# A change to a kernel

A Trainium2 kernel in raw Bass. Each change is traced through the code before it is run; then its result is given, and at the end why.

## The inputs

From the reference program:

~~~python
D_MODEL = 1024
BATCH = 1
SEQ = 512
DEPTH = 1
D_CONV = 1024
CONV_K = 31
D_RNN = 1280
LRU_HEADS = 16
LRU_BLOCK = D_RNN // LRU_HEADS
LRU_CONV_K = 4
LRU_C = 8.0
D_FF = ((int(math.ceil(8 * D_MODEL / 3)) + 255) // 256) * 256
IN_SPLITS = (2 * D_CONV, D_RNN, D_RNN, D_MODEL, D_MODEL)
D_IN = sum(IN_SPLITS)
EPS = 1e-6
D_FF_2 = 2816
N_MOD = 9
GLA_HEADS = 4
GLA_DK = D_MODEL // 2
GLA_DV = D_MODEL
GLA_HK = GLA_DK // GLA_HEADS
GLA_HV = GLA_DV // GLA_HEADS
GLA_RANK = 16
GLA_TAU = 16.0
GLA_CHUNK = 64
FOX_HEADS = 16
FOX_HD = D_MODEL // FOX_HEADS
FOX_W = FOX_HEADS * FOX_HD
Q_BLOCK = 128
SPLITS = (GLA_DK, GLA_DK, GLA_DV, GLA_RANK, GLA_DV, FOX_W, FOX_W, FOX_W, FOX_HEADS, D_MODEL, D_MODEL)
IN_COLS = 2 * GLA_DK + 2 * GLA_DV + GLA_RANK + 3 * FOX_W + FOX_HEADS + 2 * D_MODEL
_drawn_inputs = setup_inputs
def setup_inputs(seed=0):
    out = dict(first_inputs(seed))
    for name, value in second_inputs(seed + 1).items():
        if name != "x":
            out[name + "_2"] = value
    return out
def setup_inputs(seed=0):
    import zlib
    import numpy as np
    out = dict(_drawn_inputs(seed))
    spreads = {}
    factors = {'norm1_g': 4.742,
     'b_in': 2.683,
     'conv_dw_b': 10.443,
     'conv_ln_g': 28.54,
     'conv_ln_b': 29.64,
     'conv_b_out': 20.989,
     'lru_conv_b': 3.307,
     'lru_ba': 29.467,
     'lru_bx': 25.29,
     'norm2_g': 11.569,
     'norm_f_g': 2.668,
     'g_post_2': 3.064,
     'b_a_2': 4.912,
     'b_f_2': 52.408,
     'g_gla_2': 64.879,
     'w_pb_2': 4.3}
    for name, (base, spread) in spreads.items():
        noise = np.random.default_rng([zlib.crc32(name.encode()), seed]).standard_normal(out[name].shape)
        drawn = base * np.exp(spread * noise) if base else spread * noise
        out[name] = __import__('jax').numpy.asarray(drawn.astype(out[name].dtype))
    for name, factor in factors.items():
        out[name] = (out[name] * factor).astype(out[name].dtype)
    return out
~~~

## The kernel

This version passes the check below. Parts that the changes do not touch are left out, as marked.

~~~python
from contextlib import ExitStack
import concourse.bass as bass
from concourse import mybir
F32 = mybir.dt.float32
F32R = mybir.dt.float32r
I32 = mybir.dt.int32
U8 = mybir.dt.uint8
ACT = mybir.ActivationFunctionType
ALU = mybir.AluOpType
AX_X = mybir.AxisListType.X
ds = bass.ds
P = 128
T = 512
D = 1024
KD = D // P
# ... lines 16 to 18 left out
TAPS, LTAPS = 31, 4
FF = 2816
FA, FB = 12, 10
PAD, LPAD = TAPS - 1, LTAPS - 1
EPS = 1e-6
GLA_HEADS, GLA_V = 4, 256
FOX_HEADS, FOX_HD = 16, 64
TAU = 16.0
UNITS = 4 * FOX_HEADS
RING, SRING, AHEAD = 8, 4, 3
# ... lines 29 to 32 left out
def make_plan():
# ... lines 34 to 40 left out
    for name, panels, tiles in order:
# ... lines 42 to 45 left out
    p, t, panels, tiles = plan["rv"]
# ... lines 47 to 51 left out
PLAN, NPANELS = make_plan()
# ... lines 53 to 55 left out
COLS = {}
# ... lines 57 to 65 left out
FILL_B = {}
# ... lines 67 to 79 left out
GLA_EXP += ["eo", "ao"] + [f"sq{_n}" for _n in range(4)] + [f"on{_n}" for _n in range(4)]
GLA_MM = [f"m{_l}" for _l in range(8)] + ["o0", "o1", "pv0", "pv1"]
GLA_CP = ["ms"] + [f"c{_l}" for _l in range(8)] + ["ao"]
def build(nc, stream, ada, xT, cols_d, consts_d, masks_d, wa2_d, out, spill_ga, spill_gb, spill_rv):
    ctx = ExitStack()
    with ctx:
        def sb(name, shape, dt=F32):
            return ctx.enter_context(nc.sbuf_tensor(name, shape, dt))
        def sem(name):
            return ctx.enter_context(nc.semaphore(name))
# ... lines 90 to 94 left out
        b_hi = sb("b_hi", [P, FA, T], F32R)
        b_lo = sb("b_lo", [P, FA, T], F32R)
# ... lines 97 to 101 left out
        G = sb("G", [P, G_END])
        sq = sb("sq", [P, 2, T])
# ... lines 104 to 106 left out
        ones = sb("ones", [P, P])
        masks = sb("masks", [P, 8, P], U8)
        small = sb("small", [P, 8, 16])
# ... lines 110 to 115 left out
        ident = consts[:, 0, :]
        tri = consts[:, 1, :]
        def col(name, k):
            at, n = COLS[name]
            return cols[:, at + k:at + k + 1] if isinstance(k, int) else cols[:, ds(k + at, 1)]
        def tiles(at, n):
            return G[:, at:at + n * T].rearrange("p (n t) -> p n t", t=T)
        X = tiles(X0, KD)
        U = G[:, 0:XR0].rearrange("p (n t) -> p n t", t=U_ST)
        XR = G[:, XR0:X0].rearrange("p (n t) -> p n t", t=X_ST)
        RG = tiles(X0, KR)
        R5 = tiles(S0, 5)
        GA = tiles(S0, KD)
        GB = tiles(XR0, KD)
        Y = tiles(0, KD)
        STG = [sq[:, 0, :], sq[:, 1, :]]
        ADA = G[:, 0:ADA_SLOTS * D].rearrange("p (n t) -> p n t", t=D)
        ADA_SUM = G[:, KD * T + 2 * D:KD * T + 3 * D]
        SIL = tiles(KD * T + 3 * D, 2)
        QK = tiles(0, 8)
        LA = tiles(8 * T, 4)
        VA = G[:, 12 * T:20 * T].rearrange("p (n t) -> p n t", t=D)
        B0 = X0 + KD * T
        BC, KC, EE, EB, KQ, AD = (G[:, B0 + i * T:B0 + (i + 1) * T] for i in range(6))
        QX = G[:, B0 + 6 * T:B0 + 6 * T + 6 * P]
        AO = G[:, B0 + 6 * T + 6 * P:B0 + 6 * T + 12 * P]
        ON = G[:, B0 + 9 * T:B0 + 11 * T].rearrange("p (n t) -> p n t", t=GLA_V)
        LT = tiles(B0, 5)
        wa2 = G[0:16, B0 + 5 * T:B0 + 6 * T]
        RESET, LOW = sq[:, 0, :], sq[:, 1, :]
        E2 = [KC, EE]
        ONH = G[:, 0:8 * T].rearrange("p (h t e) -> p h t e", h=GLA_HEADS, e=GLA_V)
# ... lines 148 to 161 stand in the diff
        bank = [ctx.enter_context(nc.psum_tensor(f"bank{i}", [P, T], F32)) for i in range(6)]
        pair = ctx.enter_context(nc.psum_tensor("bank6", [P, 2 * T], F32))
        bank += [pair[:, 0:T], pair[:, T:2 * T]]
        ADA_ACC = pair[:, :]
        AUX, BCAST = bank[4], bank[5]
        A5 = [G[:, S0 + j * T:S0 + (j + 1) * T] for j in (6, 7, 8)] + [XR[:, KR, LPAD:X_ST], a5[:, :]]
        IG = [AUX[:, :], BCAST[:, :], G[:, S0 + 5 * T:S0 + 6 * T], sq[:, 0, :], sq[:, 1, :]]
# ... lines 169 to 177 left out
        ld_c, ld_m, ld_w2, ld_ga, ld_gb, ld_x2 = (sem(f"ld_{n}") for n in ("c", "m", "w2", "ga", "gb", "x2"))
# ... lines 179 to 206 left out
        gla_exp = sem("gla_exp")
        gla_mm = sem("gla_mm")
        gla_cp = sem("gla_cp")
        fox_nf, fox_s, fox_m, fox_p, fox_t, fox_pt, fox_o, fox_out = (
# ... lines 211 to 214 left out
        f_split, ld_f = sem("f_split"), sem("ld_f")
        ld_r, r_silu = sem("ld_r"), sem("r_silu")
        r_prod = sem("r_prod")
        oa_t = sem("oa_t")
        ld_v = sem("ld_v")
        class Steps:
            def __init__(self, eng, s):
                self.eng, self.s, self.n, self.i, self.per = eng, s, 0, None, 0
            def next(self, ins):
                self.n += 1
                ins.then_inc(self.s, 1)
                self.eng.wait_ge(self.s, self.n if self.i is None else self.i * self.per + self.n)
            def behind(self, ins):
                self.n += 1
                ins.then_inc(self.s, 1)
# ... lines 230 to 243 left out
        def bank_of(name, j):
            return bank[(PLAN[name][1] + j) % 4]
        def evac_of(name, j):
            return evac[(PLAN[name][1] + j) % 4]
# ... lines 248 to 288 left out
        def _(pool):
# ... lines 290 to 306 left out
            def add_up(norm, k):
                pool.wait_ge(sq_ready, 8 * norm + k + 1)
                if k == 1:
                    pool.tensor_tensor(SQ_ACC, sq[:, 0, :], sq[:, 1, :], ALU.add).then_inc(sq_summed, 2)
                else:
                    pool.wait_ge(sq_summed, 8 * norm + k)
                    pool.tensor_tensor(SQ_ACC, SQ_ACC, sq[:, k % 2, :], ALU.add).then_inc(sq_summed, 1)
            pool.wait_ge(const_ready, 1)
            at = 0
            for norm, stage, K in (("n1", "win", 0), ("n2", "mix", KD), ("post1", "dn2b", FB), ("pre2", "qka", 0),
                                   ("post2", "wout", KD),
                                   ("pre3", "gu3a", 0), ("post3", "dn3b", FB)):
                if K:
                    for k in range(1, KD - 1):
                        to = min(PLAN[stage][0] + ((k + 1) * K - 1) // 4 + 1 + AHEAD, NPANELS)
                        low_run(at, to)
                        add_up(NORM[norm], k)
                        at = to
                else:
                    to = PLAN[stage][0] + (AHEAD if at else 0)
# ... lines 327 to 329 left out
                    at = to
                if stage == "win":
                    for k, to in zip(range(1, KD - 1), (32, 42, 52, 62, PLAN["ga"][0] + 6, PLAN["gb"][0] - 5)):
                        low_run(at, to)
                        at = to
# ... lines 335 to 341 left out
        def _(act):
            own = Steps(act, achain)
            def split(name, i, s):
# ... lines 345 to 350 left out
                act.activation(whi[:, p % SRING, :], raw[:, p % RING, :], ACT.Copy).then_inc(hi_done, 1)
# ... lines 352 to 354 left out
            def square(norm, k, value):
                if 8 * norm + k - 1 > 0:
                    act.wait_ge(sq_summed, 8 * norm + k - 1)
                act.activation(sq[:, k % 2, :], value, ACT.Square).then_inc(sq_ready, 1)
            def pair_square(k, value, where=SQ8):
                act.activation(where[:, k, :], value, ACT.Square).then_inc(sq_ready, 1)
            def round_a(fill, val, shift=None, name=None):
                for k in range(KD):
# ... lines 363 to 365 left out
                    if shift is None:
                        act.activation(a_hi[:, k, :], tmp[:, k % 2, :], ACT.Copy).then_inc(a_hi_w, 1)
# ... lines 368 to 379 left out
            def gates_turn(name, i, begun=0):
                for pr in range(2):
# ... lines 382 to 384 left out
                    act.activation(SIL[:, pr, :], bank_of(name, 2 * pr)[:, :], ACT.Silu)\
                       .then_inc(evac_of(name, 2 * pr), 1)
                    wide_tick(name, i, 2 * pr + 1)
                    wait_evac(act, name, i, 2 * pr + 1)
                    act.activation(b_hi[:, ds(i * 2 + pr, 1), :].rearrange("p a t -> p (a t)"), tmp[:, pr, :],
                                   ACT.Copy).then_inc(b_hi_w, 1)
            def ffn_down(name, K, norm, copy):
                for m in range(KD):
                    packed_tick(name, m, K)
                    if copy:
                        wait_used(act, name, 0, ((m + 1) * K - 1) // 4)
                        act.activation(Y[:, m, :], bank_of(name, m)[:, :], ACT.Copy).then_inc(evac_of(name, m), 1)
# ... lines 397 to 416 left out
            act.activation(lru_t[:, 1, :], lru_t[:, 0, :], ACT.Exp, scale=-1.0).then_inc(lam_e, 1)
            act.activation(small[:, 7, 0:8], cols[:, COLS["c_2"][0]:COLS["c_2"][0] + 8], ACT.Silu).then_inc(silc, 1)
# ... lines 419 to 440 left out
            def lru_gates(half):
                name = f"gates{half}"
                for o in range(10):
# ... lines 444 to 451 left out
                    act.activation(IG[m] if w else R5[:, m, :], bank_of(name, o)[:, :], ACT.Sigmoid,
                                   bias=col("lru_bx" if w else "lru_ba", n)).then_inc(evac_of(name, o), 1)
            def lru_decay(half, some):
                for m in some:
# ... lines 456 to 459 left out
                    act.activation(A5[m], R5[:, m, :], ACT.Exp, scale=lru_c[:, 0, n:n + 1]).then_inc(achain, 1)
                    own.n += 1
                    act.wait_ge(achain, own.n)
                    act.activation(R5[:, m, :], R5[:, m, :], ACT.Tanh, scale=lru_c[:, 1, n:n + 1]).then_inc(decay, 1)
# ... lines 464 to 467 left out
            def first_gate(i, j):
# ... lines 469 to 474 left out
                act.activation(STG[m % 2], bank_of("ga", j)[:, :], ACT.Sigmoid, bias=col("b_in", 36 + m))\
                   .then_inc(evac_of("ga", j), 1)
                wait_evac(act, "ga", i, j)
                act.dma_start(spill_ga[:, m, :], STG[m % 2]).then_inc(stage_out[m % 2], 16)
            def second_gate(i, j):
# ... lines 480 to 482 left out
                act.activation(GB[:, m, :], bank_of("gb", j)[:, :], ACT.Sigmoid, bias=col("b_in", 44 + m))\
                   .then_inc(evac_of("gb", j), 1)
# ... lines 485 to 537 left out
            for m in range(KD + 1):
                if m < KD:
                    tick("convo", 0, 2 * m)
                if m:
                    act.wait_ge(b_val, m)
                    act.activation(b_hi[:, m - 1, :], tmp[:, (m - 1) % 2, :], ACT.Copy).then_inc(b_hi_w, 1)
# ... lines 544 to 555 left out
            for t in range(8):
                wide_tick("qka", t // 4, t % 4, 4 if t == 0 else 0)
                wait_used(act, "qka", t // 4, 4 + t % 4)
                act.activation(QK[:, t % 4 * 2 + t // 4, :], bank_of("qka", t)[:, :], ACT.Copy,
                               scale=float(P) ** -0.5 if t < 4 else 1.0).then_inc(evac_of("qka", t), 1)
# ... lines 561 to 563 left out
            act.activation(LOW[0:16, :], AUX[0:16, :], ACT.Copy).then_inc(low_out, 1)
            act.activation(LOW[32:48, :], AUX[32:48, :], ACT.Identity, bias=cols[32:48, COLS["b_f_2"][0]:NCOLS])\
               .then_inc(low_out, 1)
            def softplus_step(func, scale, bias):
                for h in range(5):
                    rows = slice(0, P) if h < 4 else slice(32, 48)
                    src = LT[rows, h, :] if func != ACT.Abs else (LA[rows, h, :] if h < 4 else LOW[rows, :])
                    if func == ACT.Ln:
                        act.activation(LT[rows, h, :], src, func, scale=scale, bias=bias).then_inc(la_ln, 1)
                    else:
                        own.next(act.activation(LT[rows, h, :], src, func, scale=scale))
            for i in range(2):
                for s in range(8):
                    tick("va", i, s, 1)
                    if i == 0 and s < GLA_HEADS:
                        act.wait_ge(la_psum, s + 1)
                        act.activation(LA[:, s, :], bank[4 + s][:, :], ACT.Identity, bias=col("b_a_2", s)).then_inc(la_z, 1)
                    if i == 0 and s == 4:
                        act.wait_ge(la_z, GLA_HEADS)
                        act.wait_ge(low_out, 2)
                        softplus_step(ACT.Abs, 1.0, 0.0)
                    if i == 0 and s == 6:
                        softplus_step(ACT.Exp, -1.0, 0.0)
                    if i == 1 and s == 2:
                        softplus_step(ACT.Ln, 1.0, 1.0)
                wait_used(act, "va", i, 7)
                for t in range(4):
                    act.activation(VA[:, t, i * SOME:(i + 1) * SOME], bank_of("va", t)[:, :], ACT.Copy)\
# ... lines 592 to 597 stand in the diff
                def wait_mm(what):
                    act.wait_ge(gla_mm, i * len(GLA_MM) + (GLA_MM.index(what) + 2))
                def keep_rows(t):
                    wait_used(act, "rv", i, 7 if t < 4 else 2 * t + 1)
                    act.wait_ge(rows_out[t % 2], i * 64 + 16 * (t // 2 + 1))
                    act.activation(tmp[:, t % 2, :], bank_of("rv", t)[:, :], ACT.Copy).then_inc(evac_of("rv", t), 1)
                    wait_evac(act, "rv", i, t)
                    place = i * 4 + (t if t < 4 else 12 + t)
                    act.dma_start(spill_rv[:, ds(place, 1), :].rearrange("p a t -> p (a t)"), tmp[:, t % 2, :])\
                       .then_inc(rows_out[t % 2], 16)
                for label in GLA_EXP:
                    kind, arg = label[:2], int(label[2:] or 0)
                    if kind == "eb":
                        wait_in("bc")
                        ins = act.activation(EB, BC, ACT.Exp, scale=1 / TAU)
                    elif kind in ("ef", "es"):
                        wait_in(f"d{arg}")
                        m = P >> arg
                        half = slice(0, m) if kind == "ef" else slice(m, 2 * m)
                        v = E2[arg % 2].rearrange("p (n m) -> p n m", m=2 * m)[:, :, half]
                        ins = act.activation(v, v, ACT.Exp, scale=-1 / TAU if kind == "ef" else 1 / TAU)
                    elif kind == "eo":
                        keep_rows(4)
                        wait_in("do")
                        ins = act.activation(E2[0], E2[0], ACT.Exp, scale=1 / TAU)
                    elif kind == "ao":
# ... lines 624 to 629 left out
                        ins = act.activation(AO[:, 3 * P:6 * P], bank[7][:, 0:3 * P], ACT.Copy)
                    else:
                        out_ps = bank[4 + arg // 2][:, arg % 2 * GLA_V:(arg % 2 + 1) * GLA_V]
                        if kind == "sq":
                            wait_mm(f"pv{arg // 2}")
                            ins = act.activation(ON[:, arg, :], out_ps, ACT.Square, accum_out=small[:, 5, arg:arg + 1])
                        else:
                            wait_in("y")
                            ins = act.activation(ONH[:, ds(i, 1), arg, :].rearrange("p a e -> p (a e)"), out_ps, ACT.Copy,
                                                 scale=small[:, 6, arg:arg + 1])
                    ins.then_inc(gla_exp, 1)
# ... lines 641 to 643 left out
                            keep_rows(2 * arg - 9)
                        tick("rv", i, 2 * arg - 2)
            for j in range(2):
                act.wait_ge(rows_out[j], 16 * (4 * GLA_HEADS + 1))
            for dst, at, landed in ((R2, 0, ld_r), (VB, 8, ld_v)):
                for g in range(2):
                    act.dma_start(dst[:, :, g * SOME:(g + 1) * SOME], spill_rv[:, at + 4 * g:at + 4 * g + 4, :])\
# ... lines 651 to 658 stand in the diff
                act.wait_ge(fox_t, u + 1)
                act.activation(PR[:, u % 2, 0:n], bank[6 + u % 2][:, 0:n], ACT.Exp,
                               bias=small[:, 6, u % 4:u % 4 + 1], accum_out=small[:, 5, u % 4:u % 4 + 1])\
                   .then_inc(fox_p, 1)
            for j in range(2):
                tick("qkb", 0, 2 * j)
                keep_qk(j)
# ... lines 666 to 668 left out
            tick("qkb", 0, 4, 1)
            act.wait_ge(r_prod, 2 * GLA_HEADS)
            fox_exp(0)
            fox_exp(1)
            for m in range(KD):
                act.wait_ge(b_val, KD + m + 1)
                act.activation(b_hi[:, m, :], tmp[:, m % 2, :], ACT.Copy).then_inc(b_hi_w, 1)
                if m % 2 and m < 7:
                    tick("qkb", 0, 5 + m // 2, 1)
                if m == 5:
                    keep_qk(2)
            for u in range(UNITS + 1):
                if 2 <= u < UNITS:
                    fox_exp(u)
                if u:
# ... lines 684 to 687 left out
                    act.activation(PT[:, w % 2, 0:n], bank[4 + w % 2][:, 0:n], ACT.Copy).then_inc(fox_pt, 1)
                if u == 1:
                    keep_qk(3)
                if u < UNITS - 16:
                    if u % 2 == 0:
                        tick("qkb", 0, 8 + u // 2, 1)
                elif u < UNITS and u % 4 < 3:
                    v = u - (UNITS - 16)
                    tick("pa", 0, 3 * (v // 4) + v % 4, 1)
                if u > 8 and u % 8 in (1, 3) and u // 8 < 7:
# ... lines 698 to 705 stand in the diff
                if m % 2:
                    tick("pa", 0, 12 + m // 2, 1)
            act.wait_ge(ld_ga, 32)
            act.wait_ge(ld_gb, 32)
            for m in range(KD + 1):
                if m < KD:
                    act.activation(GA2[:, m, :], GA2[:, m, :], ACT.Sigmoid).then_inc(gate2, 1)
                    act.activation(gb2(m), gb2(m), ACT.Sigmoid).then_inc(gate2, 1)
                    tick("pb", 0, 2 * m)
                if m:
                    act.wait_ge(b_val, 2 * KD + m)
                    act.activation(b_hi[:, m - 1, :], tmp[:, (m - 1) % 2, :], ACT.Copy).then_inc(b_hi_w, 1)
            for m in range(KD):
                tick("wout", 0, 2 * m)
                wait_used(act, "wout", 0, 2 * m + 1)
                act.activation(Y[:, m, :], bank_of("wout", m)[:, :], ACT.Copy).then_inc(evac_of("wout", m), 1)
# ... lines 722 to 729 left out
        def _(pe):
            def panel(name, i, s, ks, out_ps, ops, first, last, q0=0, done=True, ready=None):
# ... lines 732 to 734 left out
                for q, k in enumerate(ks):
                    if ready:
                        pe.wait_ge(ready[0], ready[1] + k + 1)
                    c = slice((q0 + q) * P, (q0 + q + 1) * P)
# ... lines 739 to 747 left out
            OPA, OPB = (a_hi, a_lo), (b_hi, b_lo)
            def tile8(name, i, j, ops, ready, fill, wait_ops):
                bank_free(name, i, j)
                for h in range(2):
                    if wait_ops:
                        pe.wait_ge(ready, fill + 4 * h + 4)
                    panel(name, i, 2 * j + h, range(4 * h, 4 * h + 4), bank_of(name, j)[:, :], ops, h == 0, h == 1)
# ... lines 755 to 758 left out
            def wide_turn(name, i, ops, ready, fill, halves=(0, 1), beside=None):
                for h in halves:
                    for j in range(4):
                        if h == 0:
                            bank_free(name, i, j)
                        panel(name, i, 4 * h + j, range(4 * h, 4 * h + 4), bank_of(name, j)[:, :], ops, h == 0, h == 1,
# ... lines 765 to 767 left out
            def first_turn(name, ops, ready, fill, beside=None):
                for k in range(2):
                    for j in range(4):
                        if k == 0:
                            bank_free(name, 0, j)
                        panel(name, 0, j, (k,), bank_of(name, j)[:, :], ops, k == 0, False, q0=k, done=False,
# ... lines 774 to 918 left out
            def row_panel(name, i, k, ops):
# ... lines 920 to 922 left out
                for j in range(4):
                    if k == 0:
                        bank_free(name, i, j)
                    c = slice(j * P, (j + 1) * P)
                    out_ps = bank_of(name, j)[:, :]
# ... lines 928 to 938 left out
            for h in range(GLA_HEADS):
# ... lines 940 to 944 left out
            pe.wait_ge(la_z, GLA_HEADS)
            with pe.Fori(0, GLA_HEADS) as i:
# ... lines 947 to 961 left out
                for c in range(4):
                    cc = slice(c * P, (c + 1) * P)
                    mm = pe.matmul(bank[6][:, cc], KC[:, cc], q_h[:, cc], start=True, stop=True)
                mm.then_inc(gla_mm, 1)
                for l in range(1, 8):
# ... lines 967 to 969 left out
                    for c in range(4):
                        cc = slice(c * P, (c + 1) * P)
# ... lines 972 to 985 left out
                    out_ps = bank[4 + t // 2][:, t % 2 * GLA_V:(t % 2 + 1) * GLA_V]
                    for j in range(t + 1):
                        a = AD[:, t * P:(t + 1) * P] if j == t else AO[:, place[j, t] * P:(place[j, t] + 1) * P]
                        mm = pe.matmul(out_ps, a, VA[:, j, ds(i * GLA_V, GLA_V)], start=j == 0, stop=j == t)
                    if t % 2:
                        mm.then_inc(gla_mm, 1)
# ... lines 992 to 1008 stand in the diff
                    bank_free("qkb", 0, j)
                panel("qkb", 0, q // 2, (k, k + 1), bank_of("qkb", j)[:, :], OPA, k == 0, k == 6, q0=k % 4,
                      done=q % 2 == 1)
            def pa_panel(p):
                if p % 2 == 0:
                    bank_free("pa", 0, p // 2)
                half = p % 2
                panel("pa", 0, p, range(4 * half, 4 * half + 4), bank_of("pa", p // 2)[:, :], OPB, half == 0, half == 1)
            for j in range(2):
                tile8("qkb", 0, j, OPA, opa, fill, False)
            pe.wait_ge(gla_exp, GLA_HEADS * len(GLA_EXP) + 1)
# ... lines 1020 to 1023 left out
            pe.wait_ge(r_prod, 2 * GLA_HEADS)
            for m in range(KD):
                if m >= 2:
                    pe.wait_ge(b_val, KD + m - 1)
                for t in range(4):
                    mm = pe.transpose(bank[4 + m % 2][:, t * P:(t + 1) * P],
                                      ONH[:, m // 2, t, m % 2 * P:(m % 2 + 1) * P], ident)
# ... lines 1031 to 1034 left out
            for u in range(UNITS):
# ... lines 1036 to 1040 left out
                for j in range(t + 1):
                    c = slice(j * P, (j + 1) * P)
                    mm = pe.transpose(bank[4 + u % 2][:, c], PR[:, u % 2, c], ident)
# ... lines 1044 to 1053 left out
                for j in range(t + 1):
                    mm = pe.matmul(bank[4 + u % 2][:, 0:FOX_HD], PT[:, u % 2, j * P:(j + 1) * P],
                                   VB[:, j, h * FOX_HD:(h + 1) * FOX_HD], start=j == 0, stop=j == t)
                mm.then_inc(fox_o, 1)
            pe.wait_ge(fox_out, UNITS + 2)
            for m in range(KD):
                if m >= 2:
                    pe.wait_ge(opa, FILL_A["ob"] + m - 1)
                for t in range(4):
                    mm = pe.transpose(bank[6 + m % 2][:, t * P:(t + 1) * P], OB[:, t, m * P:(m + 1) * P], ident)
# ... lines 1064 to 1078 left out
        def _(dve):
# ... lines 1080 to 1086 left out
            def rsqrt(value, n, scale, out=None):
# ... lines 1088 to 1096 left out
                ins = dve.scalar_tensor_tensor(out=y, in0=a, scalar=1.875, in1=y, op0=ALU.add, op1=ALU.mult)
                if out is None:
                    own.next(ins)
                else:
                    ins.then_inc(out, 1)
# ... lines 1102 to 1107 left out
            def lo_a(fill, k, shift=None):
                dve.wait_ge(a_hi_w, FILL_A[fill] + k + 1)
                if shift is None:
                    ins = dve.tensor_tensor(a_lo[:, k, :], tmp[:, k % 2, :], a_hi[:, k, :].bitcast(F32), ALU.subtract)
                else:
                    ins = dve.scalar_tensor_tensor(out=a_lo[:, k, :], in0=tmp[:, k % 2, :], scalar=shift(k),
                                                   in1=a_hi[:, k, :].bitcast(F32), op0=ALU.add, op1=ALU.subtract)
                ins.then_inc(opa, 1)
# ... lines 1116 to 1125 left out
            def ada_block(i, mod0, s):
# ... lines 1127 to 1129 left out
                if s == 0:
                    ins = dve.tensor_scalar(ADA_ACC, ADA[:, slot, :], c, None, ALU.mult)
                else:
                    ins = dve.scalar_tensor_tensor(out=ADA_SUM if s == 7 else ADA_ACC, in0=ADA[:, slot, :], scalar=c,
                                                   in1=ADA_ACC, op0=ALU.mult, op1=ALU.add)
                ins.then_inc(ada_used, 1)
                dve.wait_ge(ada_used, i * 8 + (8 * mod0 + s + 1 + ADA_SLOTS))
            def gate_pair(name, i, pr, at):
                wait_evac(dve, name, i, 2 * pr)
                wait_used(dve, name, i, 5 + 2 * pr)
                dve.wait_ge(opb, i * 2 + (at + pr - 1))
                dve.tensor_tensor(tmp[:, pr, :], SIL[:, pr, :], bank_of(name, 2 * pr + 1)[:, :], ALU.mult)\
                   .then_inc(evac_of(name, 2 * pr + 1), 1)
                dve.wait_ge(b_hi_w, i * 2 + (at + pr + 1))
# ... lines 1144 to 1156 left out
            def ffn(n, with_ada):
                for half, K in (("a", FA), ("b", FB)):
# ... lines 1159 to 1161 left out
                    at = FILL_B[f"ffn{n}{half}"]
# ... lines 1163 to 1191 left out
                    for m in range(KD):
# ... lines 1193 to 1198 left out
                        dve.tensor_tensor(acc[:, m, :], acc[:, m, :], bank_of(name, m)[:, :], ALU.add)\
                           .then_inc(evac_of(name, m), 1)
            dve.memset(ones[:, :], 1.0).then_inc(vchain, 1)
            own.n += 1
            dve.wait_ge(vchain, 1)
            for s, n in ((lo_done, RING), (used, SRING), (ada_used, ADA_SLOTS)):
                dve.memset(small[:, 4, 0:1], 0.0).then_inc(s, n)
                dve.wait_ge(s, n)
            for s in evac:
                dve.memset(small[:, 4, 0:1], 0.0).then_inc(s, 1)
                dve.wait_ge(s, 1)
            dve.memset(small[:, 5, 0:1], 0.0).then_inc(const_ready, 1)
# ... lines 1211 to 1213 left out
            for j in range(4):
                dve.wait_ge(sq_ready, 2 * j + 2)
                dve.tensor_tensor(SQ_FIRST[:, 2 * j, :], SQ_FIRST[:, 2 * j, :], SQ_FIRST[:, 2 * j + 1, :], ALU.add).then_inc(pair_ready, 1)
# ... lines 1217 to 1242 left out
            def conv_taps(m, lo, hi):
                dst = U[:, m, PAD:U_ST]
                even, odd = bank[6][:, :], bank[7][:, :]
                for k in range(lo, hi):
                    src, wk = U[:, m + 1, k:k + T], col("conv_dw_w", 8 * k + m)
                    acc = odd if k % 2 else even
                    if k == 0:
                        ins = dve.tensor_scalar(acc, src, wk, col("conv_dw_b", m), ALU.mult, ALU.add)
                    elif k == 1:
                        ins = dve.tensor_scalar(acc, src, wk, None, ALU.mult)
                    else:
                        ins = dve.scalar_tensor_tensor(out=tmp[:, 0, :] if k == TAPS - 2 else acc, in0=src, scalar=wk,
                                                       in1=acc, op0=ALU.mult, op1=ALU.add)
                    own.behind(ins)
                    if k == TAPS - 1:
                        own.all()
                        dve.tensor_tensor(dst, even, tmp[:, 0, :], ALU.add).then_inc(conv_done, 1)
# ... lines 1260 to 1264 left out
            for m in range(KD):
                i, j = m // 2, m % 2
                dve.wait_ge(evac[2 * j + 1], i + 2)
                dve.scalar_tensor_tensor(out=U[:, m + 1, PAD:U_ST], in0=bank[2 * j][:, :], scalar=col("b_in", 2 * m),
                                         in1=R5[:, j, :], op0=ALU.add, op1=ALU.mult).then_inc(evac[2 * j], 1)
# ... lines 1270 to 1273 left out
            def lru_conv(m):
                wait_evac(dve, "win", 0, 16 + m)
                dst, acc = XR[:, m, LPAD:X_ST], bank[6 + m % 2][:, :]
                for k in range(LTAPS):
                    src = XR[:, m + 1, k:k + T]
                    if k == 0:
                        ins = dve.tensor_scalar(acc, src, col("lru_conv_w", m), col("lru_conv_b", m), ALU.mult, ALU.add)
                    else:
                        ins = dve.scalar_tensor_tensor(out=dst if k == LTAPS - 1 else acc, in0=src,
# ... lines 1283 to 1285 left out
                dve.tensor_copy(b_hi[:, m, :], dst).then_inc(b_hi_w, 1)
                dve.wait_ge(b_hi_w, m + 1)
                dve.tensor_tensor(b_lo[:, m, :], dst, b_hi[:, m, :].bitcast(F32), ALU.subtract).then_inc(opb, 1)
# ... lines 1289 to 1293 left out
            def lru_variance(half):
                for m in range(5):
# ... lines 1296 to 1299 left out
                    dve.scalar_tensor_tensor(out=R5[:, m, :], in0=SQUARED, scalar=1.0, in1=R5[:, m, :],
                                             op0=ALU.add, op1=ALU.mult).then_inc(var_ready, 1)
                dve.wait_ge(var_ready, 5 * half + 5)
            def lru_scan(half):
                for m in range(5):
# ... lines 1305 to 1312 left out
                    dve.tensor_copy(b_hi[:, n, :], RG[:, n, :]).then_inc(b_hi_w, 1)
# ... lines 1314 to 1328 left out
            def gate_recurrent(m):
                wait_used(dve, "lruo", 0, ((m + 1) * KR - 1) // 4)
                wait_evac(dve, "gb", m // 4, m % 4)
                dve.tensor_tensor(GB[:, m, :], bank_of("lruo", m)[:, :], GB[:, m, :], ALU.mult)\
                   .then_inc(evac_of("lruo", m), 1)
            gate_recurrent(0)
            dve.wait_ge(mean_summed, 1)
            dve.tensor_scalar(small[:, 1, 0:4], AUX[:, 0:4], 1.0 / D, None, ALU.mult).then_inc(st_ready, 1)
# ... lines 1337 to 1361 left out
            for m in range(KD + 1):
                if m < KD:
# ... lines 1364 to 1366 left out
                    dve.scalar_tensor_tensor(out=tmp[:, m % 2, :], in0=bank_of("convo", m)[:, :], scalar=col("conv_b_out", m),
                                             in1=GA[:, m, :], op0=ALU.add, op1=ALU.mult).then_inc(evac_of("convo", m), 1)
                    wait_evac(dve, "convo", 0, m)
                    wait_evac(dve, "lruo", 0, m)
                    dve.tensor_tensor(tmp[:, m % 2, :], tmp[:, m % 2, :], GB[:, m, :], ALU.add).then_inc(b_val, 1)
                if m:
                    dve.wait_ge(b_hi_w, FILL_B["mix"] + m)
                    dve.tensor_tensor(b_lo[:, m - 1, :], tmp[:, (m - 1) % 2, :], b_hi[:, m - 1, :].bitcast(F32),
# ... lines 1375 to 1377 left out
            for m in range(KD):
                wait_used(dve, "mix", 0, 2 * m + 1)
                dve.tensor_tensor(X[:, m, :], X[:, m, :], bank_of("mix", m)[:, :], ALU.add)\
                   .then_inc(evac_of("mix", m), 1)
# ... lines 1382 to 1386 left out
            r1, sum2, r12 = (small[:, r, 0:4] for r in (4, 6, 5))
            rsqrt(sums[:, :, 0], 4, 1.0 / D)
            own.next(dve.tensor_copy(r1, small[:, 1, 0:4]))
# ... lines 1390 to 1392 left out
            dve.tensor_tensor(r12, r1, small[:, 1, 0:4], ALU.mult).then_inc(st_ready, 2)
# ... lines 1394 to 1401 left out
            def residual(b):
                for k in range(KD + 1):
                    if k < KD:
                        ins = dve.scalar_tensor_tensor(out=Y[:, k, :], in0=Y[:, k, :], scalar=derived[:, 3 + b, k:k + 1],
                                                       in1=BCAST[:, :], op0=ALU.mult, op1=ALU.mult)
                        if k:
                            own.behind(ins)
                        else:
                            own.n += 1
                            ins.then_inc(vchain, 1)
                    else:
                        own.all()
                    if k:
                        dve.tensor_tensor(X[:, k - 1, :], X[:, k - 1, :], Y[:, k - 1, :], ALU.add).then_inc(x_ready, 1)
# ... lines 1416 to 1424 left out
            for s, n in ((gla_in, 1), (gla_cp, 1), (fox_out, 2), (fox_t, 2), (fox_o, 2), (fox_pt, 2), (fox_p, 2)):
                dve.memset(small[:, 4, 0:1], 0.0).then_inc(s, n)
                dve.wait_ge(s, n)
            for s, n in ((gla_exp, 1), (gla_mm, 1), (rows_out[0], 16), (rows_out[1], 16)):
                dve.memset(small[:, 4, 0:1], 0.0).then_inc(s, n)
                dve.wait_ge(s, n)
            for h in range(GLA_HEADS):
                dve.wait_ge(la_ln, h + 1)
                own.next(dve.scalar_tensor_tensor(out=LA[:, h, :], in0=LA[:, h, :], scalar=0.0, in1=LT[:, h, :],
                                                  op0=ALU.min, op1=ALU.subtract))
            f_log, f_sum = LOW[32:48, :], LT[32:48, 4, :]
            dve.wait_ge(la_ln, 5)
            own.next(dve.scalar_tensor_tensor(out=f_log, in0=f_log, scalar=0.0, in1=f_sum, op0=ALU.min,
                                              op1=ALU.subtract))
            own.next(dve.tensor_tensor_scan(f_sum, ones[32:48, 0:1].to_broadcast([16, T]), f_log, 0.0, ALU.mult, ALU.add))
# ... lines 1440 to 1447 stand in the diff
                    assert GLA_IN[made[0]] == label, (GLA_IN[made[0]], label)
                    made[0] += 1
                    ins.then_inc(gla_in, 1)
                    dve.wait_ge(gla_in, i * len(GLA_IN) + (made[0] + 1))
                def copy(label, ins):
                    assert GLA_CP[copied[0]] == label, (GLA_CP[copied[0]], label)
                    copied[0] += 1
                    ins.then_inc(gla_cp, 1)
# ... lines 1456 to 1469 left out
                def level(l):
                    wait_mm(f"m{l}")
                    dve.memset(small[:, 4, 1:2], 0.0)
# ... lines 1473 to 1476 left out
                give("bc", dve.tensor_tensor_scan(BC, RESET, LA[:, ds(i, 1), :].rearrange("p a t -> p (a t)"), 0.0,
                                                  ALU.mult, ALU.add))
# ... lines 1479 to 1498 left out
                for n, (at, c) in enumerate(((0, 1), (3, 2), (5, 3))):
                    give(f"x{n}", dve.tensor_tensor(QX[:, at * P:(at + 1) * P], q_h[:, c * P:(c + 1) * P],
                                                    EB[:, c * P:(c + 1) * P], ALU.mult))
                for n, (at, src, c) in enumerate(((4, 5, 2), (1, 3, 1), (2, 4, 1))):
                    give(f"x{n + 3}", dve.tensor_scalar(QX[:, at * P:(at + 1) * P], QX[:, src * P:(src + 1) * P],
# ... lines 1504 to 1506 left out
                wait_mm("o0")
                copy("ao", dve.tensor_copy(AO[:, 0:3 * P], bank[6][:, 0:3 * P]))
                wait_exp("sq3")
                own.begin(i, RSQRT_STEPS)
                rsqrt(small[:, 5, 0:4], 4, 1.0 / GLA_V)
                own.end(GLA_HEADS)
# ... lines 1513 to 1522 stand in the diff
                dve.wait_ge(fox_s, u + 1)
                own.next(dve.tensor_tensor(s_ps[:, t * P:(t + 1) * P], s_ps[:, t * P:(t + 1) * P], tri, ALU.add))
                dve.tensor_reduce(small[:, 6, t:t + 1], s_ps[:, 0:(t + 1) * P], AX_X, ALU.max, negate=True)\
                   .then_inc(fox_m, 1)
# ... lines 1527 to 1533 stand in the diff
                dve.wait_ge(gla_exp, GLA_HEADS * len(GLA_EXP) + 1)
                for g in range(2):
# ... lines 1536 to 1541 stand in the diff
                dve.wait_ge(rows_out[j], 16 * (4 * GLA_HEADS + 1))
            for m in range(KD + 1):
                if m < KD:
                    dve.wait_ge(oa_t, m + 1)
                    if m >= 2:
                        dve.wait_ge(opb, FILL_B["oa"] + m - 1)
                    dve.tensor_scalar(tmp[:, m % 2, :], bank[4 + m % 2][:, :], col("g_gla_2", m), None, ALU.mult)\
                       .then_inc(b_val, 1)
                if m:
                    dve.wait_ge(b_hi_w, FILL_B["oa"] + m)
                    dve.tensor_tensor(b_lo[:, m - 1, :], tmp[:, (m - 1) % 2, :], b_hi[:, m - 1, :].bitcast(F32),
                                      ALU.subtract).then_inc(opb, 1)
            beside = [UNITS - 16 + u for u in (1, 4, 6, 9, 12, 14)]
            for u in range(UNITS):
# ... lines 1556 to 1561 left out
                own.next(dve.reciprocal(small[:, 1, u % 2:u % 2 + 1], small[:, 5, t:t + 1]))
                dve.tensor_scalar(OB[:, t, h * FOX_HD:(h + 1) * FOX_HD], bank[4 + u % 2][:, 0:FOX_HD],
                                  small[:, 1, u % 2:u % 2 + 1], None, ALU.mult).then_inc(fox_out, 1)
# ... lines 1565 to 1573 left out
            for m in range(KD + 1):
                if m < KD:
                    dve.wait_ge(gate2, 2 * m + 2)
                    wait_evac(dve, "pa", 0, m)
                    own.next(dve.tensor_tensor(GA2[:, m, :], pa_out(m), GA2[:, m, :], ALU.mult))
                    wait_used(dve, "pb", 0, 2 * m + 1)
                    dve.wait_ge(opb, FILL_B["merged"] + m - 1)
                    dve.tensor_tensor(tmp[:, m % 2, :], bank_of("pb", m)[:, :], gb2(m), ALU.mult)\
                       .then_inc(evac_of("pb", m), 1)
                    wait_evac(dve, "pb", 0, m)
                    dve.tensor_tensor(tmp[:, m % 2, :], tmp[:, m % 2, :], GA2[:, m, :], ALU.add).then_inc(b_val, 1)
                if m:
                    dve.wait_ge(b_hi_w, FILL_B["merged"] + m)
                    dve.tensor_tensor(b_lo[:, m - 1, :], tmp[:, (m - 1) % 2, :], b_hi[:, m - 1, :].bitcast(F32),
# ... lines 1588 to 1596 left out
def lay_panels(w):
    import numpy as np
    K, N = w.shape
# ... lines 1600 to 1603 left out
def lay_rows(w):
    K, N = w.shape
# ... lines 1606 to 1609 left out
def alternate(a, b):
    import numpy as np
    K, N = a.shape
# ... lines 1613 to 1630 left out
def kernel(**inputs):
# ... lines 1632 to 1648 left out
    at = np.cumsum([0, 512, 512, 1024, 16, 1024, 1024, 1024, 1024, 16, 1024, 1024])
# ... lines 1650 to 1690 left out
    args.append(nc.dram_tensor("spill_rv", (P, 4 * KD, T), F32, kind="Internal").ap())
# ... lines 1692 to 1695 left out
~~~

## The check

Each version is built for the chip and then run in the instruction-level simulator with its race detector on. The run must end, and the outputs must be finite and agree with the reference within bounds. A version can fail by a data race, a semaphore race, a deadlock, NaN or inf, wrong values, a read of memory that it has not written, or a refusal by the build. The simulator fills memory that was never written with NaN and refuses most reads of bytes that still belong to an earlier tile.

## Change 1, to the kernel above

~~~diff
--- before.py
+++ after.py
@@ -148,14 +148,16 @@
         R2 = G[:, B0:B0 + 8 * T].rearrange("p (n t) -> p n t", t=D)
         VB = VA
         OB = G[:, 0:8 * T].rearrange("p (n t) -> p n t", t=D)
-        QF = tiles(8 * T, 4)
         PR, PT = tiles(B0, 2), tiles(B0 + 2 * T, 2)
-        FHL, FLO, NFH, ONES_R = b_lo[:, 9, :], b_lo[32:48, 10, :], b_hi[:, 8:10, :], b_lo[:, 8, 0:P]
-        GA2, PA7 = tiles(12 * T, KD), tiles(B0 + 4 * T, 7)
+        FHL, FLO = b_lo[:, 9, :], b_lo[32:48, 10, :]
+        GA2, GB2 = tiles(12 * T, KD), tiles(B0, KD)
+        QH = [tiles(8 * T, 4)[:, 0:2, :], tiles(B0 + 4 * T, 4)[:, 0:2, :]]
+        KH = [tiles(8 * T, 4)[:, 2:4, :], tiles(B0 + 4 * T, 4)[:, 2:4, :]]
+        ROWS, FROWS = [slice(0, 64), slice(64, 128)], [slice(64, 96), slice(32, 64)]
         def gb2(m):
-            return QF[:, m, :] if m < 4 else tiles(B0, 4)[:, m - 4, :]
+            return GB2[:, (m + 4) % 8, :]
         def pa_out(m):
-            return PA7[:, m, :] if m < 7 else sq[:, 0, :]
+            return tiles(B0 + 8 * T, 3)[:, m, :] if m < 3 else tiles(8 * T, 4)[:, m - 3, :] if m < 7 else sq[:, 0, :]
         assert B0 + 11 * T <= G_END and 20 * T <= X0
         SQ8, PAIRS, SQ_FIRST = tiles(8 * T, KD), tiles(16 * T, 4), tiles(S0, KD)
         SQ_ACC = tmp[:, 1, :]
@@ -592,6 +594,8 @@
                        .then_inc(evac_of("va", t), 1)
             act.wait_ge(f_split, 1)
             act.dma_start(FHL[48:64, :].bitcast(F32), FLO.bitcast(F32)).then_inc(ld_f, 16)
+            act.dma_start(FHL[64:80, :].bitcast(F32), FHL[32:48, :].bitcast(F32)).then_inc(ld_f, 16)
+            act.dma_start(FHL[80:96, :].bitcast(F32), FLO.bitcast(F32)).then_inc(ld_f, 16)
             with act.Fori(0, GLA_HEADS) as i:
                 def wait_in(what):
                     act.wait_ge(gla_in, i * len(GLA_IN) + (GLA_IN.index(what) + 2))
@@ -651,8 +655,11 @@
                        .then_inc(landed, 16)
             def keep_qk(j):
                 wait_used(act, "qkb", 0, 2 * j + 1)
-                act.activation(QF[:, j % 4, :], bank_of("qkb", j)[:, :], ACT.Copy,
-                               scale=FOX_HD ** -0.5 if j % 2 == 0 else 1.0).then_inc(evac_of("qkb", j), 1)
+                to = (KH if j % 2 else QH)[j // 2 % 2]
+                for e in range(2):
+                    ins = act.activation(to[ROWS[e], e, :], bank_of("qkb", j)[ROWS[e], :], ACT.Copy,
+                                         scale=1.0 if j % 2 else FOX_HD ** -0.5)
+                ins.then_inc(evac_of("qkb", j), 1)
             def fox_exp(u):
                 n = (u % 4 + 1) * P
                 act.wait_ge(fox_m, u + 1)
@@ -698,8 +705,8 @@
                     keep_qk(2 * (u // 8 + 1) + u % 8 // 2)
             act.wait_ge(fox_o, UNITS + 2)
             act.dma_start(GA2[:, :, :], spill_rv[:, 2 * KD:3 * KD, :]).then_inc(ld_ga, 16)
-            act.dma_start(QF[:, :, :], spill_rv[:, 3 * KD:3 * KD + 4, :]).then_inc(ld_gb, 16)
-            act.dma_start(tiles(B0, 4), spill_rv[:, 3 * KD + 4:4 * KD, :]).then_inc(ld_gb, 16)
+            act.dma_start(GB2[:, 4:8, :], spill_rv[:, 3 * KD:3 * KD + 4, :]).then_inc(ld_gb, 16)
+            act.dma_start(GB2[:, 0:4, :], spill_rv[:, 3 * KD + 4:4 * KD, :]).then_inc(ld_gb, 16)
             for m in range(KD):
                 act.wait_ge(ob_t, m + 1)
                 act.activation(a_hi[:, m, :], bank[6 + m % 2][:, :], ACT.Copy).then_inc(a_hi_w, 1)
@@ -992,17 +999,14 @@
             def scores(u):
                 h, t = u // 4, u % 4
                 n = (t + 1) * P
-                r = slice(FOX_HD * (h % 2), FOX_HD * (h % 2 + 1))
-                at = h // 2 % 2 * 2
+                q, k = QH[h // 2 % 2][:, h % 2, :], KH[h // 2 % 2][:, h % 2, :]
                 s_ps = bank[6 + u % 2][:, 0:n]
                 pe.wait_ge(fox_p, u + 1)
                 if t == 0:
                     pe.wait_ge(fox_nf, h + 1)
                     wait_evac(pe, "qkb", 0, h // 2 * 2)
                     wait_evac(pe, "qkb", 0, h // 2 * 2 + 1)
-                pe.matmul(s_ps, QF[r, at, t * P:(t + 1) * P], QF[r, at + 1, 0:n], start=True, stop=False)
-                pe.matmul(s_ps, ONES_R[32:64, :], NFH[32:64, h % 2, 0:n], start=False, stop=True)\
-                  .then_inc(fox_s, 1)
+                pe.matmul(s_ps, q[:, t * P:(t + 1) * P], k[:, 0:n], start=True, stop=True).then_inc(fox_s, 1)
             def qk_half(q):
                 j, k = q // 4, 2 * (q % 4)
                 if k == 0:
@@ -1440,8 +1444,10 @@
             own.next(dve.tensor_scalar(f_log, f_sum, -1.0, None, ALU.mult))
             own.next(dve.tensor_copy(FHL[32:48, :], f_log))
             dve.tensor_tensor(FLO, f_log, FHL[32:48, :].bitcast(F32), ALU.subtract).then_inc(f_split, 1)
-            own.next(dve.tensor_copy(ONES_R, ones[:, :]))
-            own.next(dve.tensor_tensor(small[32:64, 7, :], ident[32:64, 32:48], ident[32:64, 48:64], ALU.add))
+            for e in range(2):
+                at = FROWS[e].start
+                own.next(dve.tensor_tensor(small[FROWS[e], 7, :], ident[FROWS[e], at:at + 16], ident[FROWS[e], at + 16:at + 32],
+                                           ALU.add))
             with dve.Fori(0, GLA_HEADS) as i:
                 made, copied = [0], [0]
                 def give(label, ins):
@@ -1513,10 +1519,18 @@
                 give("y", dve.tensor_copy(small[:, 6, 0:4], small[:, 1, 0:4]))
                 assert made[0] == len(GLA_IN) and copied[0] == len(GLA_CP)
             def forget_sums(h):
-                if h >= 2:
-                    dve.wait_ge(fox_s, 4 * (h - 1))
-                dve.tensor_scalar(NFH[32:64, h % 2, :], FHL[32:64, :].bitcast(F32),
-                                  small[32:64, 7, h:h + 1], None, ALU.mult).then_inc(fox_nf, 1)
+                if h >= 4:
+                    dve.wait_ge(fox_s, 4 * (h - 3))
+                rows = FROWS[h % 2]
+                dve.tensor_scalar(KH[h // 2 % 2][rows, h % 2, :], FHL[rows, :].bitcast(F32),
+                                  small[rows, 7, h:h + 1], None, ALU.mult).then_inc(fox_nf, 1)
+            def beside_heads(pair):
+                q, k = QH[pair], KH[pair]
+                for e in range(2):
+                    empty = slice(96, 128) if e == 0 else slice(0, 32)
+                    dve.memset(q[FROWS[e], e, :], 1.0)
+                    dve.memset(q[empty, e, :], 0.0)
+                    dve.memset(k[empty, e, :], 0.0)
             def maximum(u):
                 t = u % 4
                 s_ps = bank[6 + u % 2]
@@ -1527,7 +1541,8 @@
             def keep_pa(m):
                 wait_used(dve, "pa", 0, 2 * m + 1)
                 dve.tensor_copy(pa_out(m), bank_of("pa", m)[:, :]).then_inc(evac_of("pa", m), 1)
-            dve.wait_ge(ld_f, 16)
+            beside_heads(0)
+            dve.wait_ge(ld_f, 48)
             forget_sums(0)
             for t in range(4):
                 dve.wait_ge(r_silu, t + 1)
@@ -1536,6 +1551,8 @@
                     v = ONH[:, 2 * g:2 * g + 2, t, :]
                     dve.tensor_tensor(v, v, R2[:, t, g * SOME:(g + 1) * SOME].rearrange("p (h e) -> p h e", h=2), ALU.mult)\
                        .then_inc(r_prod, 1)
+            dve.wait_ge(r_prod, 2 * GLA_HEADS)
+            beside_heads(1)
             maximum(0)
             maximum(1)
             for j in range(2):
~~~

### Trace

1. The diff, hunk by hunk.
 - Names: `QF`, `NFH`, `ONES_R` and `PA7` go. `QH`/`KH` pair 0 sits at 8T..12T, pair 1 at B0+4T..B0+8T. `GB2` is B0..B0+8T. `pa_out` moves to B0+8T..B0+11T, then 8T..12T, then `sq`.
 - ACT: two more `ld_f` DMAs into `FHL[64:80]` and `FHL[80:96]`.
 - `keep_qk`: two half-partition activations, one increment.
 - Gate loads target `GB2`.
 - PE `scores`: one K=128 matmul instead of two.
 - DVE: selectors in `small[FROWS[e], 7, :]`.
 - `forget_sums` writes into `KH` and waits from h=4; new `beside_heads`.
 - The `ld_f` wait becomes 48; `r_prod` is waited before `beside_heads(1)`.

2. Does the one matmul compute the same score? For even h, `QH[..][:,0,:]` holds q on rows 0:64, ones on 64:96, zero on 96:128. `KH` holds k on 0:64, forget terms on 64:96, zero on 96:128. For odd h, q and k are on 64:128, ones against forget terms on 32:64, and zeros on 0:32. Every one of the 128 rows has a writer in both operands, so no unwritten row enters the product. The output is `s_ps` with n at most 512 fp32, one bank, `start=True, stop=True`.

3. Are the forget terms right on rows 64:96? `FHL[64:80]` receives `FHL[32:48]` (high part) and `FHL[80:96]` receives `FLO`. The selector for e=0 is `ident[64:96, 64:80] + ident[64:96, 80:96]`, so column h is one at partitions 64+h and 80+h. The product leaves hi and lo of head h, summed by the 32 ones. For e=1 the selector is the old formula at 32:64. Both [32,16] shapes agree with `small`'s 16 columns. The scalar, the input and the output start in the same quadrant.

4. Are the DMAs ordered? The copy into `FHL[32:48]` goes through `own.next`, then FLO's subtraction increments `f_split`; ACT runs `act.wait_ge(f_split, 1)` before all three DMAs. None reads another's destination: the second reads 32:48, the first writes 48:64. Three times 16 is 48, and `dve.wait_ge(ld_f, 48)` is the full total, so partial arrivals cannot satisfy it. The Trainium skill's page "DMA: Bandwidth & Descriptors" warns against intermediate counts on a shared semaphore; the full sum avoids that. No printed line still waits for 16.

5. Can `beside_heads(0)` hit live bytes at 8T..12T? This was `LA`, whose printed GLA reader is DVE's own `tensor_tensor_scan(BC, RESET, LA[...])`, long finished in that loop. ACT's `LA` reads come before `la_ln`, already waited. `QK` and `ONH` end at 8T and `VB` starts at 12T. ACT's `keep_qk(0)` may run at the same time, but writes rows 0:64 at e=0 and 64:128 at e=1, disjoint from the memsets' 64:128 and 0:64.

6. Pair 1 lies over the upper half of `R2` (B0..B0+8T). `r_prod` reaches `2 * GLA_HEADS` = 8 after 4 t times 2 g multiplies. DVE now waits for 8 before `beside_heads(1)`, and the ACT silu of R2 precedes through `r_silu`. ACT's first write there is `keep_qk(2)` at m=5, after `act.wait_ge(r_prod, 2 * GLA_HEADS)`. `PR` and `PT` end at B0+4T, so they do not meet it.

7. Does PE see the memsets, which carry no increment? Head 0 waits `fox_nf` 1, raised by `forget_sums(0)`, later on DVE than `beside_heads(0)`. Head 2 waits `fox_nf` 3, from a call that follows `beside_heads(1)` if it stands in the unit loop; that call site is left out. In `keep_qk` likewise only e=1's activation increments. The Trainium skill's PSUM page calls the ScalarE and VectorE queues strict FIFO, and these signals sit on engine instructions, which update at completion, not on a nop. An earlier instruction of the same queue is then covered. A same-engine read after write would need more, but the reader here is PE, and DVE and ACT do not read these bytes back.

8. The relaxed wait in `forget_sums`. Head h reuses the slot of head h-4, whose last score is u = 4(h-4)+3, so `fox_s` is 4(h-3). h=4 waits 4; h=15 waits 48, the scores of head 11. Heads 0 to 3 have four distinct slots. The new threshold is lower than the old 4(h-1), so it adds no cycle.

9. Reuse by `keep_qk`. j=4 at u=9 and j=5 at u=11 write pair 0, last read by heads 0 and 1, u at most 7; ACT has passed `fox_exp(9)`, which follows `fox_m` 10 and so scores 0..9. j=12 and 13 at u=41 and 43 rewrite pair 0 after heads 8 and 9 (u≤39). j=14 and 15 at u=49 and 51 go to pair 1 after heads 10 and 11 (u≤47). `scores` waits both evacuations at t=0.

10. Does `pa_out` overwrite a live head? `beside` gives u = 49, 52, 54, 57, 60, 62 for m = 0..5. m=0..2 use B0+8T..B0+11T, above R2 and within the assert. m=3 lands on `QH[0]` slot 0 at u=57. Pair 0 last serves heads 12 and 13, u=48..55. By DVE's iteration 57 the maxima at least through 56 must have run for unit 57 to arrive, each behind `dve.wait_ge(fox_s, u + 1)`, so scores 0..55 are complete. m=4, 5 and 6 come later still, and no `keep_qk` writes pair 0 after j=13. The exact placement inside the loop is left out, but no plausible position reaches back two units.

11. Gate loads. `gb2(m)` for m<4 is `GB2` slots 4..7, loaded from `3*KD..3*KD+4`; m≥4 gives slots 0..3, loaded from the rest: the order matches. Both follow `act.wait_ge(fox_o, UNITS + 2)`, with `fox_o` seeded at 2, so all 64 units have finished with pair 1, `PR` and `PT`. `pa_out` shares nothing with `GB2`: B0+8T begins where it ends.

12. Operand rules. The memsets and the forget write start at partitions 0, 32, 64 and 96 with 32 rows each; the activations use 64 rows from 0 and 64. The matmul's operands are both fp32 in `G`. `FHL` is read through `bitcast(F32)`. Removed names appear in no printed line.

13. Weighing. No fault was found. The riskiest access is the placement of kept pa tiles over pair 0 while fox still runs, closed by the `fox_s` wait in `maximum`; next are the unsignalled memsets and first half of `keep_qk`, closed by FIFO order and the later increment. The left-out call sites of `forget_sums` and `keep_pa` are the remaining doubt. The forecast is that the version should pass.

Verdict before the run: it passes the check (chance of passing: 82 in 100).

### Result

The version passed the check. It also gave the right result on a Trainium2 chip.

## Why change 1 passed

A near version failed with a data race:

~~~text
RaceCondition: Single-core race (core 0)
WRITE(G) without proper synchronization with prior op READ(G) which is DVE instruction #1146, but this WRITE is only synchronized with DVE instructions through #1134.
Prior Instruction I-15507 : DVE TensorTensor wait:S[gla_exp]>=101 out=[dt.float32@G_set+512:[[20271, 128], [1024, 2], [1, 256]]] in=[dt.float32@G_set+512:[[20271, 128], [1024, 2], [1, 256]], dt.float32@G_set+16687:[[20271, 128], [1, 512]]] op=AluOpType.mult  update:S[r_prod]++1
Current Instruction I-15513 : DVE Memset out=[dt.float32@G_set+1314031:[[20271, 32], [1, 512]]] mode=Const constant=1065353216 
~~~

From that version to this one:

~~~diff
--- before.py
+++ after.py
@@ -1552,4 +1552,5 @@
                     dve.tensor_tensor(v, v, R2[:, t, g * SOME:(g + 1) * SOME].rearrange("p (h e) -> p h e", h=2), ALU.mult)\
                        .then_inc(r_prod, 1)
+            dve.wait_ge(r_prod, 2 * GLA_HEADS)
             beside_heads(1)
             maximum(0)
~~~

The place most easily broken is `beside_heads(1)`. `QH[1]` and `KH[1]` occupy B0+4T to B0+8T, the upper half of `R2`, which DVE has just read in the `r_prod` multiplies. `dve.wait_ge(r_prod, 2 * GLA_HEADS)` keeps it right: four `t` times two `g` give eight increments, so all eight multiplies have ended before the first memset.

The near version lacks only that line. Its message pairs I-15507, a multiply, with I-15513, a Memset. The memset address 1314031 is 64 × 20271 + 16687: partition 64, column 16687. Constant 1065353216 is the bit pattern of 1.0, so this is `dve.memset(q[FROWS[e], e, :], 1.0)` with e = 0. The multiply reads 512 columns at 16687, which is `R2[:, t, ...]` for t = 2, g = 0: the same bytes.

The rule comes from the message: a DVE write over bytes that an earlier DVE instruction reads must be ordered by a wait or an explicit drain, since the write was "only synchronized with DVE instructions through #1134" while the reader is #1146. Queue order alone did not count. PE sees the memsets through later `fox_nf` increments, and the run accepted this.

The trace in hindsight. The forecast was right. Step 6 decided it: it found that pair 1 lies over the upper half of `R2`, counted 8 increments and named the DVE wait that the near version lacks. It did not state that DVE's own order would not suffice; the message does.

Step 13 ranked the kept pa tiles above this overlap, though the only failing run shown is at the overlap.

Steps 7, 10 and 13 rested partly on left-out call sites of `forget_sums` and `keep_pa`; step 10's "no plausible position" is a guess. The passing run settles these placements for the checker. The chip run gave the right result. The near version on a chip: not run.

To carry over. When a change lays a new buffer over one that the same VectorE queue has just read, check for a wait on the last reader's increment before the first new write, even a memset, and count that the wait covers every reader.
